# A change to a kernel

A Trainium2 kernel in raw Bass. Each change is traced through the code before it is run; then its result is given, and at the end why.

## The inputs

From the reference program:

~~~python
D_MODEL = 2048
BATCH = 1
SEQ = 256
DEPTH = 1
HEAD_DIM = 128
SB_HEADS = 8
DSA_HEADS = 8
IDX_HEADS = 16
IDX_DIM = 64
TOPK_MAX = 256
D_FF = 5632
CONV_WIDTH = 3
Q_BLOCK = 128
ROPE_THETA = 10000.0
NORM_EPS = 1e-6
N_MOD = 6
SB_WIDTH = SB_HEADS * HEAD_DIM
DSA_WIDTH = DSA_HEADS * HEAD_DIM
IDX_Q_WIDTH = IDX_HEADS * IDX_DIM
IN_SPLIT_SIZES = (SB_WIDTH, SB_WIDTH, SB_WIDTH, DSA_WIDTH, DSA_WIDTH, DSA_WIDTH,
                  IDX_Q_WIDTH, IDX_DIM, IDX_HEADS, D_MODEL, D_MODEL)
IN_WIDTH = 3 * SB_WIDTH + 3 * DSA_WIDTH + IDX_Q_WIDTH + IDX_DIM + IDX_HEADS + 2 * D_MODEL
N_META = 16
CONV_W = D_MODEL // 2
N_CONV_GROUPS = 16
CONV_K = 3
RWKV_W = D_MODEL // 2
HEAD_N = 64
N_RWKV_HEADS = RWKV_W // HEAD_N
DECAY_LORA = 96
AAA_LORA = 96
GATE_LORA = 256
FFN_K = 3
RMS_EPS = 1e-6
GN_EPS = 64e-5
DECAY_SCALE = math.exp(-0.5)
CONV_COLS = 3 * CONV_W
RWKV_COLS = 3 * RWKV_W + DECAY_LORA + AAA_LORA + GATE_LORA
IN_COLS = CONV_COLS + RWKV_COLS
def setup_inputs(seed=0):
    out = dict(first_inputs(seed))
    for name, value in second_inputs(seed + 1).items():
        if name != "x":
            out[name + "_2"] = value
    return out
def setup_inputs(seed=0):
    import zlib
    import numpy as np
    out = dict(_drawn_inputs(seed))
    spreads = {}
    factors = {'conv_b': 4.674,
     'w_decay_up_2': 8.0,
     'a_up_2': 3.4,
     'k_k_2': 8.0,
     'ln_x_w_2': 2.995,
     'ln_x_b_2': 7.735}
    for name, (base, spread) in spreads.items():
        noise = np.random.default_rng([zlib.crc32(name.encode()), seed]).standard_normal(out[name].shape)
        drawn = base * np.exp(spread * noise) if base else spread * noise
        out[name] = jnp.asarray(drawn.astype(out[name].dtype))
    for name, factor in factors.items():
        out[name] = (out[name] * factor).astype(out[name].dtype)
    return out
~~~

## The kernel

This version passes the check below. Parts that the changes do not touch are left out, as marked.

~~~python
import math
from contextlib import ExitStack
import numpy as np
import concourse.bass as bass
from concourse import mybir
F32 = mybir.dt.float32
F32R = mybir.dt.float32r
I32 = mybir.dt.int32
ACT = mybir.ActivationFunctionType
ALU = mybir.AluOpType
AX = mybir.AxisListType.X
P = 128
D = 2048
WORK = 18432
KD = D // P
T = 256
META = 16
NT = META + T
F = 5632
KF = F // P
HD = 128
IDX_HEADS = 16
IDX_D = 64
TOPK = 64
UNIT = 256
KH = KD // 2
SLOT = KH * UNIT
NSLOT = 4
LATE = 512
NLATE = 4 * D // LATE
LATE_AT = 448
SBUF_START = 16512
HALO = 2
MIX_AT = META - HALO
CONV_AT = MIX_AT - HALO
NMIX = NT - MIX_AT
NCONV = NT - CONV_AT
EPS = 1e-6
GN_EPS = 64e-5
DECAY_SCALE = math.exp(-0.5)
NEG = -1e30
UNSEEN = -1e38
TAKEN = -3e38
BIG = 1e30
C = 64
NG = 5
MID = C // 2
META_MID = META // 2
RH = 16
RN = 64
W = 1024
KW = W // P
LORA = 96
SB_OFF = 0
DSA_OFF = 3 * W
QI_OFF = 6 * W
KI_OFF = 7 * W
WI_OFF = KI_OFF + IDX_D
GATE_OFF = WI_OFF + IDX_HEADS
RW_OFF = 3 * W
LORA_OFF = RW_OFF + 3 * W
GD_OFF = LORA_OFF + 2 * LORA
PARAMS = [("c", KD), ("b_ada", 6 * KD), ("g_mix", KD), ("g_ffn", KD), ("g_final", KD),
          ("conv_w", 3 * 2 * KF), ("conv_b", 2 * KF),
          ("g_pre_mix", KD), ("g_post_mix", KD), ("g_pre_ffn", KD), ("g_post_ffn", KD),
          ("conv_w2", 3 * KW), ("mu_rkv", 3 * KW), ("mu_gd", 2), ("mu_wd", 1), ("mu_ad", 1),
          ("w0", KW), ("a0", KW), ("k_k", KW), ("k_a", KW), ("r_k", KW), ("ln_w", KW), ("ln_b", KW),
          ("conv_ffn", 3 * KF)]
LEVELS = [2, 4, 8, 16, 32]
META_LEVELS = 3
CONSTS = [("ident", P), ("tri", P), ("heads", P), ("past", 384), ("seen", 384), ("invf", 2), ("sign", 2), ("pick", 30),
          ("causal", P), ("first", C), ("first_turned", C), ("halves", C)] + [(f"level{b}", C) for b in LEVELS]
STREAM = [("ada", 1, 32, 4, 1), ("sb", 4, 6, 3, 1), ("ki", 1, 2, 2, 3), ("qi", 1, 8, 4, 1), ("dsa", 4, 6, 3, 1),
          ("merge", 8, 6, 3, 1), ("wo", 4, 4, 4, 1), ("up", 11, 8, 4, 1), ("down", 11, 4, 4, 1),
          ("rkv", 3, 8, 4, 1), ("lora", 1, 4, 4, 2), ("conv2", 4, 6, 3, 1),
          ("mix2", 2, 8, 4, 1), ("up2", 11, 8, 4, 1), ("down2", 11, 4, 4, 1)]
PLAN = {p[0]: p for p in STREAM}
AFTER = {a[0]: b[0] for a, b in zip(STREAM, STREAM[1:])}
CROSSED = ("up", "rkv", "up2")
def pair_of(phase, u, i):
    if phase in CROSSED and first(i) and u < 4:
        return u % 2, u // 2
    return u // 2, u % 2
def last_unit(phase, s, i):
    return 2 if phase in CROSSED and first(i) and s == 0 else 2 * s + 1
def offsets(table):
    at, where = 0, {}
    for name, width in table:
        where[name] = (at, at + width)
        at += width
    return where, at
def landed_before():
    count, before = [0] * NSLOT, {}
    for name, iters, units, slots, dmas in STREAM:
        before[name] = list(count)
        for s in range(slots):
            count[s] += 16 * dmas * iters * (units // slots)
    return before
def units_before():
    count, before = 0, {}
    for name, iters, units, _, _ in STREAM:
        if name != "ada":
            before[name] = count
            count += iters * units
    return before
def feature_major(w):
    return w.rearrange("(k p) n -> p k n", p=P)
def first(i):
    return isinstance(i, int) and i == 0
class Steps:
    def __init__(self, eng, sem):
        self.eng, self.sem, self.base, self.i, self.per, self.n = eng, sem, 0, 0, 0, 0
    def begin(self, i, per=None):
        if first(i) or (per is not None and self.per == 0):
            self.base, self.n = self.base + self.n, 0
        if first(i) and per is None:
            self.i, self.per = 0, 0
        else:
            self.i, self.per = i, self.n if per is None else per
        self.n = 0
    def end(self):
        assert self.per == 0 or self.n == self.per, (self.n, self.per)
    def settle(self):
        assert self.per == 0 and first(self.i), (self.per, self.i)
        self.base, self.n = self.base + self.n, 0
    def leave(self, count):
        self.base, self.i, self.per, self.n = self.base + count * self.per, 0, 0, 0
    def mark(self, ins):
        self.n += 1
        ins.then_inc(self.sem, 1)
    def wait(self):
        self.eng.wait_ge(self.sem, self.base + self.i * self.per + self.n)
    def __call__(self, ins):
        self.mark(ins)
        self.wait()
def repeat(eng, count, body):
    body(0)
    if count > 1:
        with eng.Fori(1, count) as i:
            body(i)
def rotated(eng, count, body):
    body(0, count == 1)
    if count > 2:
        with eng.Fori(1, count - 1) as i:
            body(i, False)
    if count > 1:
        body(count - 1, True)
def build(nc, A, out):
    before, unit0 = landed_before(), units_before()
    with ExitStack() as ctx:
        cursor = [SBUF_START]
        def sb(name, shape, dt=F32, at=None):
            where = cursor[0] if at is None else at
            t = nc.alloc_sbuf_tensor_at(name, shape, dt, offset=where, align_bytes=32)
            if at is None:
                cursor[0] += -(-4 * int(np.prod(shape[1:])) // 32) * 32
            return t
        def sem(name):
            return ctx.enter_context(nc.semaphore(name))
        bank = ctx.enter_context(nc.psum_tensor("bank", [P, 8, 512], F32))
        ring = sb("ring", [P, NSLOT, SLOT])
        whi_at = cursor[0]
# ... lines 163 to 233 left out
        hi_done, lo_done, used = sem("hi_done"), sem("lo_done"), sem("used")
        x_hi, x_lo = sem("x_hi"), sem("x_lo")
        tile_done = sem("tile_done")
        h_scaled, h_hi, h_lo, h_meta = sem("h_scaled"), sem("h_hi"), sem("h_lo"), sem("h_meta")
# ... lines 238 to 280 left out
        evac = {n: sem(f"{n}_evac") for n in ("ki", "qi", "up", "rkv", "lora", "conv2", "mix2", "up2")}
# ... lines 282 to 441 left out
        def _(sp):
# ... lines 443 to 503 left out
            phase("up", up_units("up", A["w_up"]))
            phase("down", row_units(A["w_down"]))
            w2 = A["w_in_2"]
            phase("rkv", halves_of("rkv", w2, lambda s: RW_OFF + s * UNIT, W))
# ... lines 508 to 524 left out
            phase("up2", up_units("up2", A["w_gate_up_2"]))
# ... lines 526 to 533 left out
        def square_tiles(n, ks, src, ready=None):
            for k in ks:
                if ready:
                    ready(k)
                squares_made["act"] += 1
                nc.scalar.activation(sq[:, k, 0:n], src(k), ACT.Square).then_inc(squared, 1)
        def load_root_table():
            n = norms["act"]
            nc.scalar.activation(root_table[:, n:n + 1], epsc[:, 0:1], ACT.Sqrt)
        def norm_root(act, n):
            norms["act"] += 1
            act.wait_ge(summed, norms["act"])
            nc.scalar.activation(rms[:, 0:n], bank[:, 0, 0:n], ACT.Sqrt, scale=1.0 / D, bias=epsc[:, 0:1]).then_inc(rooted, 1)
        def norm_pe(pe, n, free=None, free_squares=1, added=False):
            if free:
                pe.wait_ge(*free)
            made = squares_made["pe"]
            squares_made["pe"] += KD
            ks = [0] + list(range(KD // 2, KD)) if added else list(range(KD))
            for k in ks:
                pe.wait_ge(squared, made + max(KD // 2 + 1 if added else free_squares, k + 1))
                last = nc.tensor.matmul(bank[:, 0, 0:n], ones[:], sq[:, k, 0:n], start=k == 0, stop=k == KD - 1)
            last.then_inc(summed, 1)
        def norm_inverse(dve, n, step):
            norms["dve"] += 1
            dve.wait_ge(rooted, norms["dve"])
            step(nc.vector.reciprocal(rms[:, 0:n], rms[:, 0:n]))
        handed = {"act": 0, "dve": 0}
        def hand_act(n, shift=None):
            m = handed["act"]
            handed["act"] += 1
            for k in range(KD):
                nc.scalar.wait_ge(h_scaled, KD * m + k + 1)
                if shift is None:
                    ins = nc.scalar.activation(hhi[:, k, 0:n], hT[:, k, 0:n], ACT.Copy)
                else:
                    ins = nc.scalar.activation(hhi[:, k, 0:n], hT[:, k, 0:n], ACT.Identity, bias=shift[:, k:k + 1])
                ins.then_inc(h_hi, 1)
        def hand_dve(src, g, n, shift=None, beside=None):
            m = handed["dve"]
            handed["dve"] += 1
            lag = 3
            for at in range(KD + lag):
                if at < KD:
                    nc.vector.scalar_tensor_tensor(hT[:, at, 0:n], src[:, at, :], g[:, at:at + 1], rms[:, 0:n], ALU.mult, ALU.mult)\
                        .then_inc(h_scaled, 1)
                if beside:
                    beside(at)
                k = at - lag
                if k < 0:
                    continue
                nc.vector.wait_ge(h_hi, KD * m + k + 1)
                nc.vector.scalar_tensor_tensor(hlo[:, k, 0:n], hT[:, k, 0:n], 0.0 if shift is None else shift[:, k:k + 1],
                                               hhi[:, k, 0:n].bitcast(F32), ALU.add, ALU.subtract).then_inc(h_lo, 1)
        x1 = res[:, :, META:NT]
        h1 = (hhi[:, :, 0:T], hlo[:, :, 0:T])
        hx1 = hx[:, :, :, 0:T]
        @block.tensor
        def _(pe):
            pe.wait_ge(ones_set, 1)
            pe.wait_ge(consts_in, 16)
            norm_pe(pe, T)
            handed_on = [0]
            def keep_warm(b, count):
                for _ in range(count):
                    nc.tensor.matmul(bank[:, b, 0:T], ones[:], consts[:, 0:T], start=True, stop=True)
            def tile_handed(k):
                pe.wait_ge(h_lo, KD * (handed_on[0] - 1) + k + 1)
            def hand_over(quarter):
                pe.wait_ge(h_lo, KD * (handed_on[0] - 1) + (quarter + 1) * (KD // 4))
            for b in range(2):
                pe.wait_ge(ada_used, (b + 1) * KD)
                for m in range(KD):
                    last = nc.tensor.matmul(bank[:, 1, b * KD + m:b * KD + m + 1], acc[:, b, m * P:(m + 1) * P],
                                            ones[:, 0:1], start=True, stop=True)
                last.then_inc(ada_summed, 1)
            def late_sum(b):
                pe.wait_ge(late_used, b * KD + KD)
                for m in range(LATE // P):
                    col = b * (LATE // P) + (LATE_AT + m)
                    dst = bank[:, 7, col:col + 1] if isinstance(b, int) else bank[:, 7, bass.ds(col, 1)]
                    last = nc.tensor.matmul(dst, late_acc[:, m * P:(m + 1) * P], ones[:, 0:1], start=True, stop=True)
                last.then_inc(late_summed, 1)
            keep_warm(2, 10)
            phase_end(pe, 1)
            keep_warm(2, 10)
            phase_end(pe, 2, meet=False)
            handed_on[0] += 1
            def halves(quarter, k=KH):
                return range(quarter % 2 * (k // 2), (quarter % 2 + 1) * (k // 2))
            def project(phase, n, i, token_major, dst, between=None):
                for quarter in range(4):
                    half = quarter // 2
                    if first(i) and n == 0 and phase == "sb":
                        hand_over(quarter)
                    is_split(pe, phase, 2 * n + half, quarter % 2, i)
                    w = parts(half, KH, UNIT)
                    for t in range(2):
                        tt = slice(t * P, (t + 1) * P)
                        for k in halves(quarter):
                            kk_ = half * KH + k
                            to, start, stop = bank[:, dst, t * T:(t + 1) * T], kk_ == 0 and t == 0, half == 1 and k == KH - 1
                            if token_major:
                                a, b = [x[:, kk_, tt] for x in h1], [x[:, k, :] for x in w]
                            else:
                                a, b = [x[:, k, tt] for x in w], [x[:, kk_, :] for x in h1]
                            last = threefold(to, a, b, start, stop)
                    last.then_inc(used, 1)
                    if between:
                        between(quarter)
            def attend_values(e, probs):
                o = bank[:, 3, e * T:(e + 1) * T]
                nc.tensor.matmul(o, vS[:, 0, e * HD:(e + 1) * HD], probs[:, e, 0:T], start=True, stop=False)
                return nc.tensor.matmul(o[:, P:T], vS[:, 1, e * HD:(e + 1) * HD], probs[:, e, T:384], start=False, stop=True)
            def sb_scores(i):
                pe.wait_ge(q_read, i)
                pe.wait_ge(k_read, i)
                for e in range(2):
                    z = bank[:, 4 + e, :]
                    nc.tensor.matmul(z[:, 0:T], kT[:, e, 0:P], qT[:, e, :], start=True, stop=True)
                    nc.tensor.matmul(z[:, T:384], kT[:, e, P:T], qT[:, e, P:T], start=True, stop=True)\
                        .then_inc(z_done, 1)
            def sb_sums(i):
                for e in range(2):
                    pe.wait_ge(sp_done, i * 2 + (e - 1))
                    sp_ = s_e[:, e, :]
                    nc.tensor.matmul(bank[:, 6 + e, 0:T], const("tri"), sp_[:, 0:T], start=True, stop=False)
                    nc.tensor.matmul(bank[:, 6 + e, P:T], ones[:], sp_[:, T:384], start=False, stop=True)
                    nc.tensor.matmul(bank[:, 6 + e, T:384], const("tri"), sp_[:, T:384], start=True, stop=True)\
                        .then_inc(s_done, 1)
            def sb_values(i):
                pe.wait_ge(v_read, i)
                for e in range(2):
                    pe.wait_ge(w_done, i * 2 + (e - 1))
                    attend_values(e, s_f).then_inc(o_done, 1)
            def sb(i):
                if not first(i):
                    pe.wait_ge(q_read, i)
                project("sb", 0, i, False, 0)
                if not first(i):
                    sb_scores(i)
                    late_sum(i + -1)
                project("sb", 1, i, False, 1)
                if not first(i):
                    sb_sums(i)
                    pe.wait_ge(v_read, i)
                project("sb", 2, i, True, 2)
                if not first(i):
                    sb_values(i)
            repeat(pe, 4, sb)
            sb_scores(4)
            late_sum(3)
            for quarter in range(4):
                half = quarter // 2
                is_split(pe, "ki", half, quarter % 2, 0)
                w = [half_of(x, half, quarter % 2, KI_N).rearrange("p (k n) -> p k n", k=KH // 2) for x in (whi, wlo)]
                tiles_in = [(k, quarter * (KH // 2) + k) for k in range(KH // 2)]
                for k, kk_ in tiles_in:
                    threefold(bank[:, 0, 0:T], [x[:, k, 0:P] for x in w], [x[:, kk_, :] for x in h1], kk_ == 0, kk_ == KD - 1)
                for k, kk_ in tiles_in:
                    last = threefold(bank[0:IDX_HEADS, 0, T:2 * T], [x[:, k, P:144] for x in w], [x[:, kk_, :] for x in h1],
                                     False, kk_ == KD - 1)
                last.then_inc(used, 1)
            sb_sums(4)
            def head_dots(h):
                j, e = h // 2, 64 * (h % 2)
                pe.wait_ge(evac["ki"], 2)
                pe.wait_ge(evac["qi"], j + 1)
                if h == 0:
# ... lines 703 to 804 left out
                                                 [y[:, k, 0, :], y[:, k, 1, :]], k == 0 and t == 0, k == KW - 1)
                        last.then_inc(used, 1)
            repeat(pe, 8, merge)
            late_sum(NLATE - 1)
            phase_end(pe, 6, stands_for=4)
            def quarter_of_pair(phase, s, u, quarter, i, rhs, width, free, wide=False):
                half = quarter // 2
                is_split(pe, phase, u, quarter % 2, i)
                w = parts(u, KH, UNIT)
                by_tile = phase in CROSSED and first(i) and s == 0
                def product(t, k):
                    q = 2 * s + t
                    a, start, stop = [x[:, k, t * P:(t + 1) * P] for x in w], half == 0 and k == 0, half == 1 and k == KH - 1
                    x = rhs[:, half * KH + k]
                    if wide:
                        return twofold(q, a, x, start, stop)
                    return threefold(bank[:, q, 0:width], a, [x[:, 0, :], x[:, 1, :]], start, stop)
                if quarter == 0:
                    for t in range(2 if by_tile else 1):
                        free(2 * s + t)
                if by_tile:
                    for k in halves(quarter):
                        tile_handed(half * KH + k)
                        for t in range(2):
                            last = product(t, k)
                else:
                    for t in range(2):
                        if quarter == 0 and t:
                            free(2 * s + 1)
                        for k in halves(quarter):
                            last = product(t, k)
                last.then_inc(used, 1)
            def pair_of_tiles(phase, s, i, rhs, width, free, wide=False, between=None):
                for quarter in range(4):
                    quarter_of_pair(phase, s, 2 * s + quarter // 2, quarter, i, rhs, width, free, wide)
                    if between:
                        between(quarter)
            def token_sums(n):
                pe.wait_ge(tok_squared, KD * n)
                cols = slice(0 if n == 1 else MIX_AT, NT)
                for k in range(KD):
                    last = nc.tensor.matmul(bank[:, 6, cols], ones[:], tok_squares[:, k, cols], start=k == 0, stop=k == KD - 1)
                if n == 1:
                    for k in range(KD):
                        last = nc.tensor.matmul(bank[:, 7, 0:T], gf_squared[:, k:k + 1].to_broadcast([P, P]), tok_squares[:, k, META:NT],
                                                start=k == 0, stop=k == KD - 1)
                last.then_inc(tok_summed, 1)
            def linear(phase, src, free=None, sums=None):
                _, count, per, _, _ = PLAN[phase]
                def body(i):
                    def bank_free(q):
                        if not first(i):
                            if free:
                                free(i, q)
                            else:
                                pe.wait_ge(evac[phase], i * per + (q + 1 - per))
                    if first(i):
                        for u in range(4):
                            s, half = pair_of(phase, u, i)
                            for quarter in (2 * half, 2 * half + 1):
                                quarter_of_pair(phase, s, u, quarter, i, *src(s)[0:2], bank_free, src(s)[2])
                            if u == 2 and sums:
                                token_sums(sums)
                    for s in range(2 if first(i) else 0, per // 2):
                        pair_of_tiles(phase, s, i, *src(s)[0:2], bank_free, wide=src(s)[2])
                repeat(pe, count, body)
            def by_rows(phase):
                _, count, per, _, _ = PLAN[phase]
                def body(i):
                    for u in range(per):
                        pe.wait_ge(x_lo, x_number(phase, u, i) + 1)
                        b = [xs[:, u % 2, n, 0:T] for n in range(2)]
                        for h in range(2):
                            is_split(pe, phase, u, h, i)
                            for m in range(h * KW, (h + 1) * KW):
                                last = threefold(bank[:, m // 2, (m % 2) * T:(m % 2 + 1) * T],
                                                 [x[:, u % 2, m * P:(m + 1) * P] for x in (whi, wlo)], b,
                                                 first(i) and u == 0 and m % 2 == 0, False)
                            last.then_inc(used, 1)
                repeat(pe, count, body)
            by_rows("wo")
            phase_end(pe, 7, meet=False)
            norm_pe(pe, T, free=(tile_done, TOLD["wo"] + 2))
            keep_warm(1, 12)
            phase_end(pe, 8, meet=False)
            handed_on[0] += 1
            linear("up", lambda s: (hx1, T, True), free=lambda i, q: pe.wait_ge(joined, i * 8 + (q - 7)))
            phase_end(pe, 9)
            by_rows("down")
            phase_end(pe, 10, meet=False)
            phase_end(pe, 11, meet=False)
            phase_end(pe, 12, meet=False)
            handed_on[0] += 1
            linear("rkv", lambda s: (hx, NT, False), sums=1)
            phase_end(pe, 13, meet=False)
            for s in range(2):
                pair_of_tiles("lora", s, 0, hx, NT, lambda q: pe.wait_ge(evac["rkv"], 2 * KW + q + 1))
            phase_end(pe, 14, meet=False)
            def beside_conv2(k):
                if k == 5:
                    pe.wait_ge(kk_squared, 1)
                    pe.wait_ge(evac["rkv"], 3 * KW)
                    for j in range(KW):
                        last = nc.tensor.matmul(bank[0:RH, 6, 0:NT], pick_heads(j), squares[:, j, :], start=j == 0, stop=j == KW - 1)
                    last.then_inc(kk_summed, 1)
                if 7 <= k < 7 + 2 * KW:
                    n = k - 7
                    u, j = n // KW, n % KW
                    if n == 0:
                        pe.wait_ge(lora_landed, 32)
                        pe.wait_ge(lora_ready, 1)
                    elif n == 1:
                        pe.wait_ge(kk_floored, 1)
                    else:
                        pe.wait_ge(loraup_evac, n - 1)
                    nc.tensor.matmul(bank[:, 6 + (n + 1) % 2, 0:NT], ring[0:LORA, 3, u * W + j * P:u * W + (j + 1) * P],
                                     wdad[0:LORA, u, :], start=True, stop=True).then_inc(loraup_tiles, 1)
                if 24 <= k < 24 + KW:
                    j = k - 24
                    if j < 2:
                        pe.wait_ge(kk_inverse, 1)
                        pe.wait_ge(loraup_evac, 2 * KW)
                    else:
                        pe.wait_ge(kk_scaled, j - 1)
                    for e in range(2):
                        last = nc.tensor.matmul(bank[e * RN:(e + 1) * RN, 6 + j % 2, 0:NT],
                                                const("ident")[0:RH, 2 * j + e:2 * j + e + 1].to_broadcast([RH, RN]), per_head,
                                                start=True, stop=True)
                    last.then_inc(kk_spread, 1)
            for i in range(4):
                def conv_bank(q):
                    if i:
                        pe.wait_ge((b_copied, c_copied, x_read)[q // 2], i * 2 + (q % 2 - 1))
                    elif q < 4:
                        pe.wait_ge(evac["lora"], q + 1)
                    else:
                        pe.wait_ge(evac["rkv"], 2 * KW + q + 1)
                for s in range(3):
                    pair_of_tiles("conv2", s, i, hx[:, :, :, CONV_AT:NT], NCONV, conv_bank, between=lambda quarter: beside_conv2(12 * i + 4 * s + quarter))
            phase_end(pe, 15)
            rows = halves_of_p
            def mm(out_ap, a, b, start=True, stop=True):
                return nc.tensor.matmul(out_ap, a, b, start=start, stop=stop, skip_group_check=True)
            def stationary(src, pad, i, e, a, g):
                return pad[rows[e], i, :] if g == 0 else tiles[rows[e], src + i, a:a + C]
            def both(i, e, a, g):
                if g == 0:
                    return raM[rows[e], i, :, :].rearrange("p a t -> p (a t)")
                return tiles[rows[e], R_AT + i:A_AT + i + 1:A_AT - R_AT, a:a + C]
            def gram_nb(g):
                for j, i, c, e, s, a in combos(g):
                    o = bank[rows[s], 3 + j % 2, j // 2 * P:(j // 2 + 1) * P]
                    if g:
                        o = o.rearrange("p (a t) -> p a t", a=2)
                    last = mm(o, stationary(B_AT, bM, i, e, a, g), both(i, e, a, g))
                last.then_inc(nb_done, 1)
            def gram_kb(g):
                for j, i, c, e, s, a in combos(g):
                    o = bank[rows[s], 3 + j % 2, j // 2 * P:(j // 2 + 1) * P]
                    if g:
                        o = o.rearrange("p (a t) -> p a t", a=2)
                    last = mm(o, stationary(K_AT, kM, i, e, a, g), both(i, e, a, g))
                last.then_inc(kb_done, 1)
            def gram_nt(g, b0):
                for j, i, c, e, s, a in combos(g):
                    last = mm(bank[rows[s], b0 + j % 2, j // 2 * C:(j // 2 + 1) * C], stationary(A_AT, raM[:, :, 1, :], i, e, a, g),
                              stationary(B_AT, bM, i, e, a, g))
# ... lines 972 to 1134 left out
                xl(g)
            for g in range(1, NG):
                h, n = g - 1, g + 1
                more = n < NG
                widen(g, 0)
                after(h)
                deepen(g, 0)
                um(h)
                widen(g, 1)
                if h:
                    qt(h)
                deepen(g, 1)
                if h:
                    r2(h)
                widen(g, 2)
                sums(h)
                deepen(g, 2)
                if h:
                    pe.wait_ge(r2_ready, h)
                if more:
                    pe.wait_ge(feat_done, n + 1)
                    gram_nb(n)
                if h:
                    hop(h, 0)
                widen(g, 3)
                if more:
                    pe.wait_ge(nb_ready, n + 1)
                    gram_kb(n)
                deepen(g, 3)
                if h:
                    hop(h, 1)
                if more:
                    pe.wait_ge(kb_ready, n + 1)
                    gram_nt(n, 3)
                widen(g, 4)
                tokens_b(g)
                tokens_k(g)
                if h:
                    hop(h, 2)
                deepen(g, 4)
                tokens_v(g)
                tokens_a(g)
                if h:
                    carried(h)
                if more:
                    bonus(n)
            h = NG - 1
            after(h)
            um(h)
            qt(h)
            r2(h)
            sums(h)
            for n in range(3):
                hop(h, n)
            carried(h)
            phase_end(pe, 16)
            for j in range(KW):
                nc.tensor.matmul(bank[:, j, 0:NT], const("heads"), zr[:, j, :], start=True, stop=True).then_inc(mean_raw, 1)
            for j in range(KW):
                pe.wait_ge(y_squared, j + 1)
                nc.tensor.matmul(bank[:, j, 0:NT], const("heads"), kk[:, j, :], start=True, stop=True).then_inc(var_raw, 1)
            pe.wait_ge(gate_landed, 16)
            gup = ring[:, 3, 0:2 * W].rearrange("p (k n) -> p k n", k=2)
            for j in range(KW):
                pe.wait_ge(var_read, j + 1)
                products(bank[:, j, 0:NT], [(gup[:, k, j * P:(j + 1) * P], gd[:, k, :]) for k in range(2)]).then_inc(gate_tiles, 1)
            phase_end(pe, 17)
            def mix(i):
                for u in range(8):
                    pe.wait_ge(x_lo, x_number("mix2", u, i) + 1)
                    w = parts(u, 2, W)
                    for k in range(2):
                        is_split(pe, "mix2", u, k, i)
                        for m in range(KW):
                            if not first(i) and u == 0 and k == 0:
                                pe.wait_ge(evac["mix2"], i * KW + (m + 1 - KW))
                            last = threefold(bank[:, m, 0:NMIX], [x[:, k, m * P:(m + 1) * P] for x in w],
                                             [x[:, u % 2, k * NMIX:(k + 1) * NMIX] for x in (xhi, xlo)], u == 0 and k == 0,
                                             u == 7 and k == 1)
                        last.then_inc(used, 1)
            repeat(pe, 2, mix)
            phase_end(pe, 18, meet=False)
            norm_pe(pe, NMIX, free=(evac["mix2"], KW + 2), added=True)
            keep_warm(1, 12)
            phase_end(pe, 19, meet=False)
            phase_end(pe, 20, meet=False)
            handed_on[0] += 1
            linear("up2", lambda s: (hx[:, :, :, META - HALO:NT], T + HALO, False) if s % 2 == 0 else
                   (hx[:, :, :, META:NT], T, True), sums=2)
            phase_end(pe, 21)
            by_rows("down2")
            phase_end(pe, 22, meet=False)
            norm_pe(pe, T, free=(tile_done, TOLD["down2"] + 2), free_squares=2)
            phase_end(pe, 23)
        @block.scalar
        def _(act):
            step = Steps(act, act_step)
            act.wait_ge(params_in, 16)
            nc.scalar.activation(cact[:], param("c"), ACT.Silu).then_inc(cact_ready, 1)
            act.wait_ge(ones_set, 1)
            act.wait_ge(x_loaded, 16)
            load_root_table()
            square_tiles(T, range(KD), lambda k: x1[:, k, :])
            norm_root(act, T)
            ahead(round_unit, "ada", 0, True)
            phase_end(act, 1)
            hand_act(T, mod[:, 0, :])
            for n in range(4):
                act.wait_ge(angle_done, n + 1)
                dst = (tabs128[:, n % 2, 0:T], tabs64[:, n % 2, :])[n // 2]
                nc.scalar.activation(dst, turns[:, n, :], ACT.Sin).then_inc(sines, 1)
            phase_end(act, 2)
            def attended(i, o_sem, yT):
                act.wait_ge(o_sem, i * 2)
                nc.scalar.activation(tile(yT, i * 2 - 2), bank[:, 3, 0:T], ACT.Copy)
                nc.scalar.activation(tile(yT, i * 2 - 1), bank[:, 3, T:2 * T], ACT.Copy).then_inc(o_read, 1)
            def sb_softplus(i):
                for e in range(2):
                    act.wait_ge(zm_done, i * 2 + (e - 1))
                    step(nc.scalar.activation(s_b[:, e, :], s_a[:, e, :], ACT.Abs))
                    step(nc.scalar.activation(s_c[:, e, :], s_b[:, e, :], ACT.Exp, scale=-1.0))
                    nc.scalar.activation(s_d[:, e, :], s_c[:, e, :], ACT.Ln, bias=ones[:, 0:1]).then_inc(l_done, 1)
            def sb_weights(i):
                for e in range(2):
                    act.wait_ge(d_done, i * 2 + (e - 1))
                    nc.scalar.activation(s_f[:, e, :], s_b[:, e, :], ACT.Exp).then_inc(w_done, 1)
            def sb(i, last):
                if not first(i):
                    step.begin(i - 1, 4)
                round_unit("sb", 2, i)
                round_unit("sb", 3, i)
                if not first(i):
                    sb_softplus(i)
                round_unit("sb", 4, i)
                round_unit("sb", 5, i)
                if not first(i):
                    sb_weights(i)
                ahead(round_unit, "sb", i, last)
                if not first(i):
                    attended(i, o_done, yaT)
                    step.end()
            rotated(act, 4, sb)
            step.leave(3)
            sb_softplus(4)
            ahead(round_unit, "ki", 0, True)
            sb_weights(4)
            for u in range(2, 8):
                round_unit("qi", u, 0)
                if u == 3:
                    attended(4, o_done, yaT)
            def head_relus(h0, h1):
                for h in range(h0, h1):
                    act.wait_ge(dots_done, h + 1)
                    if h >= 2:
                        act.wait_ge(relu_used, h - 1)
                    nc.scalar.activation(relu[:, (h % 2) * 384:(h % 2 + 1) * 384], bank[:, dots_bank(h), 0:384], ACT.Relu,
                                         scale=IDX_D ** -0.5 * IDX_HEADS ** -0.5).then_inc(relu_done, 1)
            def dsa_exps(i):
                for e in range(2):
                    act.wait_ge(max_done, i * 2 + (e - 1))
                    nc.scalar.activation(s_b[:, e, 0:P], s_a[:, e, 0:P], ACT.Exp, bias=small[:, 8 * e:8 * e + 1],
                                         accum_out=small[:, 8 * e + 2:8 * e + 3])
                    nc.scalar.activation(s_b[:, e, P:384], s_a[:, e, P:384], ACT.Exp, bias=small[:, 8 * e + 1:8 * e + 2],
                                         accum_out=small[:, 8 * e + 3:8 * e + 4]).then_inc(exp_done, 1)
            def dsa_turned(i):
                for e in range(2):
                    act.wait_ge(turned, i * 2 + (e - 1))
# ... lines 1302 to 1365 left out
            round_half("up", 1, 0, 1)
# ... lines 1367 to 1369 left out
            def linear_act(phase, read, roots=None):
                _, count, per, _, _ = PLAN[phase]
                def body(i, last):
                    crossed = phase in CROSSED and first(i)
# ... lines 1374 to 1389 left out
            def up(s, i):
                if s == 0 and not first(i):
                    act.wait_ge(acted, i * 4)
                multiplied(act, "up", last_unit("up", s, i), i)
# ... lines 1394 to 1402 left out
                if s % 2:
                    for t in range(2):
                        act.wait_ge(evac["up"], i * 8 + (2 * s - 2 + t + 1))
                        nc.scalar.activation(sa[:, s - 1 + t, :], cv[:, 2 * s - 2 + t, 0:T], ACT.Silu).then_inc(silu_done, 1)
            linear_act("up", up)
# ... lines 1408 to 1433 left out
            hand_raw(TOLD["down"], lambda f: x1[:, f, :], behind_halo, twice_scaled, lambda: round_half("rkv", 1, 0, 1))
# ... lines 1435 to 1437 left out
            def rkv(s, i):
# ... lines 1439 to 1444 left out
            linear_act("rkv", rkv, roots=1)
# ... lines 1446 to 1567 left out
            def mix(i, last):
# ... lines 1569 to 1578 left out
                if last:
                    round_unit("up2", 0, 0)
                    round_half("up2", 1, 0, 0)
# ... lines 1582 to 1590 left out
            round_half("up2", 1, 0, 1)
# ... lines 1592 to 1595 left out
            def up2(s, i):
                if s == 0 and not first(i):
                    act.wait_ge(evac["up2"], i * 8)
# ... lines 1599 to 1603 left out
                else:
                    multiplied(act, "up2", last_unit("up2", s, i), i)
                    for t in range(2):
                        nc.scalar.activation(us[:, 2 * s + t, :], bank[:, 2 * s + t, T:2 * T], ACT.Copy).then_inc(rest2_copied, 1)
                    for t in range(2):
                        act.wait_ge(evac["up2"], i * 8 + (2 * s - 2 + t + 1))
                        nc.scalar.activation(sa[:, s - 1 + t, :], cv[:, 2 * s - 2 + t, 0:T], ACT.Silu).then_inc(silu2_done, 1)
            linear_act("up2", up2, roots=2)
# ... lines 1612 to 1620 left out
        def _(dve):
# ... lines 1622 to 1909 left out
            rest_half("up", 1, 0, 0)
            norm_inverse(dve, T, step)
            phase_end(dve, 7, meet=False)
            hand_dve(x1, gain[:, 1, :], T, mod[:, 3, :], lambda at: rest_half("up", 1, 0, 1) if at == 6 else None)
            phase_end(dve, 8)
            def linear_dve(phase, read, inverses=None):
                _, count, per, _, _ = PLAN[phase]
                def body(i, last):
                    step.begin(i)
                    crossed = phase in CROSSED and first(i)
# ... lines 1920 to 1937 left out
            def up(s, i):
                for t in range(2):
# ... lines 1940 to 1949 left out
                    nc.vector.scalar_tensor_tensor(c[:, 2:T], b[:, 0:T - 2], pcol("conv_w", f), c[:, 2:T],
                                                   ALU.mult, ALU.add).then_inc(evac["up"], 1)
                if s % 2:
                    for t in range(2):
                        dve.wait_ge(silu_done, i * 4 + (s - 1 + t + 1))
                        dve.wait_ge(evac["up"], i * 8 + (2 * s + t + 1))
                        nc.vector.tensor_tensor(tile(actT, i * 4 + (s - 1 + t)), sa[:, s - 1 + t, :],
                                                cv[:, 2 * s + t, 0:T], ALU.mult).then_inc(acted, 1)
            linear_dve("up", up)
# ... lines 1959 to 1979 left out
            for at in range(KD + 3):
                if at == 0:
                    first_half_read(dve, "down")
                if at == KW:
                    rest_half("rkv", 1, 0, 0)
# ... lines 1985 to 1990 left out
                if at == KW + 3:
                    rest_half("rkv", 1, 0, 1)
# ... lines 1993 to 2010 left out
            def scale_tokens(dst, src, f, waits=True):
                if waits:
                    dve.wait_ge(evac["rkv"], f - 1)
# ... lines 2014 to 2017 left out
            def rkv(s, i):
                multiplied(dve, "rkv", last_unit("rkv", s, i), i)
                for q in (2 * s, 2 * s + 1):
                    scale_tokens(zt[:, q % 2, :], bank[:, q, 0:NT], i * 8 + q, waits=not (first(i) and s == 0))
                for q in (2 * s, 2 * s + 1):
                    f = i * 8 + q
                    shift(tile(zr, f), zt[:, q % 2, :], pcol("mu_rkv", f), f, evac["rkv"])
# ... lines 2025 to 2030 left out
            linear_dve("rkv", rkv, inverses=1)
# ... lines 2032 to 2302 left out
            def mix(i, last):
# ... lines 2304 to 2315 left out
                if last:
                    rest_unit("up2", 0, 0)
                    rest_half("up2", 1, 0, 0)
# ... lines 2319 to 2329 left out
            def add_mixed(at):
# ... lines 2331 to 2342 left out
                if at == 8:
                    rest_half("up2", 1, 0, 1)
# ... lines 2345 to 2350 left out
            def up2(s, i):
                if s % 2 == 0:
                    multiplied(dve, "up2", last_unit("up2", s, i), i)
                    for t in range(2):
                        q = 2 * s + t
                        if not first(i):
                            dve.wait_ge(evac["up2"], i * 8 + (q - 7))
# ... lines 2358 to 2365 left out
                    for t in range(2):
                        q = 2 * s + t
                        nc.vector.scalar_tensor_tensor(cv[:, q, 0:T], cv[:, q + 2, 0:T], pcol("conv_ffn", 4 * i + (s + t)),
                                                       cv[:, q, 0:T], ALU.mult, ALU.add).then_inc(evac["up2"], 1)
                else:
                    for t in range(2):
# ... lines 2372 to 2377 left out
                        nc.vector.tensor_tensor(tile(actT, i * 4 + (s - 1 + t)), sa[:, s - 1 + t, :],
                                                us[:, q, :], ALU.mult).then_inc(evac["up2"], 1)
            linear_dve("up2", up2, inverses=2)
# ... lines 2381 to 2504 left out
~~~

## The check

Each version is built for the chip and then run in the instruction-level simulator with its race detector on. The run must end, and the outputs must be finite and agree with the reference within bounds. A version can fail by a data race, a semaphore race, a deadlock, NaN or inf, wrong values, a read of memory that it has not written, or a refusal by the build. The simulator fills memory that was never written with NaN and refuses most reads of bytes that still belong to an earlier tile.

## Change 1, to the kernel above

~~~diff
--- before.py
+++ after.py
@@ -76,7 +76,7 @@
           ("mix2", 2, 8, 4, 1), ("up2", 11, 8, 4, 1), ("down2", 11, 4, 4, 1)]
 PLAN = {p[0]: p for p in STREAM}
 AFTER = {a[0]: b[0] for a, b in zip(STREAM, STREAM[1:])}
-CROSSED = ("up", "rkv", "up2")
+CROSSED = ()
 def pair_of(phase, u, i):
     if phase in CROSSED and first(i) and u < 4:
         return u % 2, u // 2
~~~

### Trace

1. The diff has one hunk: `CROSSED = ("up", "rkv", "up2")` becomes `CROSSED = ()`. Every printed test `phase in CROSSED` is now false. The places touched are `pair_of`, `last_unit`, `by_tile` in `quarter_of_pair`, and `crossed` in `linear_act` and `linear_dve`. They concern banks 0 to 3, the unit order of the weight ring, the counts taken by `multiplied`, the `h_lo` waits of the tensor queue, and what the left-out bodies of `linear_act` and `linear_dve` do under `crossed`. No shape changes.

2. `pair_of` for first(i), u = 0..3. Before: (0,0), (1,0), (0,1), (1,1). After: (0,0), (0,1), (1,0), (1,1). In `linear`, u=0 runs quarters 0,1 of pair 0, u=1 runs quarters 2,3 of pair 0, then u=2,3 do pair 1. Each bank still starts at `half == 0 and k == 0` and stops at `half == 1 and k == KH - 1`. Accumulation in banks 0 to 3 stays whole.

3. `last_unit` for s=0: before 2, after 1. Pair 0 now ends with unit 1, so the readers' threshold matches the new order. Pair 1 keeps unit 3. Does the loader deliver units in the same order? `up_units`, `halves_of` and their column choice are in left-out lines; if they use `pair_of`, they follow. No finding rests on this.

4. `token_sums` for "rkv" still runs after u == 2, in banks 6 and 7, while pairs 0 and 1 hold banks 0 to 3. First use of those two banks by pair 3 comes later on the same queue. That placement does not clash with the new order of units.

5. Bank freeing at first(i): `bank_free` does nothing when first(i), so the loop `for t in range(2 if by_tile else 1)` and the later `free(2 * s + 1)` have no effect in that trip. The else branch frees bank 2s+1 before t=1 in later trips, as those trips already did.

6. The waits inside the branch that is now dead are next:
`for k in halves(quarter): tile_handed(half * KH + k)`.
`tile_handed` is `pe.wait_ge(h_lo, KD * (handed_on[0] - 1) + k + 1)`. For "up", handed_on is 2, so the first wait was h_lo >= 17, and across units 0 to 2 the waits reached 32. The else branch contains no wait on `h_lo`. Does another wait on the tensor queue cover the activation tiles?

7. Candidates before the first "up" matmul: `by_rows("wo")`, `phase_end(pe, 7, meet=False)`, `norm_pe(pe, T, ...)`, `keep_warm(1, 12)`, `phase_end(pe, 8, meet=False)`. `norm_pe` waits on `squared`, which precedes the root and the scaling. The body of `phase_end` is left out, yet phase 2 ends with the same `meet=False` and "sb" follows with `hand_over(quarter)`, an explicit wait on `h_lo`; so this form is not the handover of the tiles. Also the vector queue reaches `phase_end(dve, 8)` only after all of `hand_dve`.

8. `is_split(pe, "up", 0, 0, 0)` waits on the weight split. Could that imply the tiles? Unit 1's first half is split by `rest_half("up", 1, 0, 0)`, before `norm_inverse(dve, T, step)`; unit 0 comes earlier in the same sequence of units. Unit 1's second half is split at `at == 6`, when k = 3 is next to be handed. So no split wait for unit 0 or unit 1 implies that tiles 0 to 15 are in place.

9. First trip by hand: unit 0, quarter 0, t = 0, k = 0..3 reads `rhs[:, 0..3]` of `hx1`, the pair of `hhi` and `hlo`. The writers are `hand_act`-style activations into `hhi` (h_hi) and the `scalar_tensor_tensor` into `hlo` with `.then_inc(h_lo, 1)`. These come after the root and reciprocal; the matmuls can issue straight after `keep_warm`. The Trainium skill's overview page says that engines run in parallel and synchronise only through semaphores. Nothing orders the read with the write.

10. "rkv" and "up2" lose the same waits: `phase_end(pe, 12, meet=False)` and `phase_end(pe, 20, meet=False)` are each followed directly by `linear`. "lora" and "conv2" come later and never waited themselves.

11. Could a hang come first? The non-crossed paths of the left-out `linear_act` and `linear_dve` bodies might round unit 1 in a way that disagrees with the early halves; that cannot be settled from the printed lines. The tensor queue's missing wait is met at the first unit of "up", ahead of such bodies. Older contents of tiles 0 to 3 of `hx`, which the first quarter reads, were written in phase 2, so stale finite values rather than unwritten bytes are the natural content there.

12. Forecast: unordered tensor reads of `hx` against scalar and vector writes, in "up" first, on every schedule. Wrong values would accompany it, but the detector should meet the race first.

Verdict before the run: it fails with a data race (chance of passing: 4 in 100).

### Result

The version failed with a data race.

~~~text
RaceCondition: Single-core race (core 0)
READ(hx_53) without proper synchronization with prior op WRITE(hx_53) which is DVE instruction #947, but this READ is only synchronized with DVE instructions through #940.
Prior Instruction I-16833 : DVE TensorScalarPtr wait:S[h_hi]>=17 out=[dt.float32r@hx_53_set+272:[[8704, 128], [1, 256]]] in=[dt.float32@hraw_54_set+272:[[8704, 128], [1, 256]], dt.float32@mod_62_set+48:[[96, 128], [1, 1]], dt.float32@hx_53_set:[[8704, 128], [1, 256]]] op0=AluOpType.add reverse0=False op1=AluOpType.subtract reverse1=False apply_transpose=False is_tensor_scalar_addr=False is_scalar_tensor_tensor=True is_tensor_tensor_scan=False negate_second_output=False  update:S[h_lo]++1
Current Instruction I-4258 :  PE Matmult wait:S[lo_done]>=245 out=[dt.float32@bank_set:[[4096, 128], [1, 512]]] in=[dt.float32r@hx_53_set:[[8704, 128], [272, 2], [1, 256]], dt.float32r@whi_50_set:[[4096, 128], [1, 128]]] start_tensor_calc=True stop_tensor_calc=False tile_size=(128, 128) tile_position=(0, 0) 
~~~

## Trying a fix

Steps 6 and 9 found it: DVE #947 writes tile 0 of `hlo` under `h_hi`>=17, while the PE read waits only on `lo_done`>=245 and is synchronized with DVE only through #940. All three `linear` phases need `h_lo` waits; token sums should follow pair 0's last unit, now 1.

~~~diff
--- before.py
+++ after.py
@@ -863,6 +863,8 @@
                             s, half = pair_of(phase, u, i)
                             for quarter in (2 * half, 2 * half + 1):
+                                if s == 0:
+                                    hand_over(quarter)
                                 quarter_of_pair(phase, s, u, quarter, i, *src(s)[0:2], bank_free, src(s)[2])
-                            if u == 2 and sums:
+                            if u == last_unit(phase, 0, i) and sums:
                                 token_sums(sums)
                     for s in range(2 if first(i) else 0, per // 2):
~~~

`hand_over` waits for `h_lo` 20, 24, 28 and 32 in "up", exactly the four tiles that each quarter of pair 0 reads; "rkv" and "up2" get the same. Token sums after unit 1 are not held back by unit 2 while readers of pair 0 want the root. The remaining risk is the left-out split order in `linear_act` and `linear_dve`, or a `tok_squared` count that arrives late; either would show as a deadlock. Passing is more likely than not. Chance of passing: 72 in 100.

The patched version produced NaN or inf.

~~~text
NonfiniteError: squares_68 has 10327 nonfinite elements, 29.66164981617647%
~~~

### A second try, on top of the first

The `hx_53` race is gone; the first patch fell short of a second fault that it had hidden. The message reports 10327 nonfinite elements in `squares_68`, 29.66 % of 34816, that is one [128, 272] tile. `squares` feeds the per-head sums in `beside_conv2`, after "rkv". An ordinary normalised product hardly overflows a square, so its input likely lacks a proper token scale. `CROSSED = ()` also cleared `crossed` in `linear_act` and `linear_dve`. Their left-out bodies likely tie the first trip's early splits, and the root and inverse of `roots=1` and `inverses=1`, to that flag. A repair can keep that reader schedule while `pair_of` and `last_unit` keep the plain order. Naming the three phases at both flags does it. Token sums return to `u == 2`, the place which that schedule was built for.

~~~diff
--- before.py
+++ after.py
@@ -866,5 +866,5 @@
                                     hand_over(quarter)
                                 quarter_of_pair(phase, s, u, quarter, i, *src(s)[0:2], bank_free, src(s)[2])
-                            if u == last_unit(phase, 0, i) and sums:
+                            if u == 2 and sums:
                                 token_sums(sums)
                     for s in range(2 if first(i) else 0, per // 2):
@@ -1373,5 +1373,5 @@
                 _, count, per, _, _ = PLAN[phase]
                 def body(i, last):
-                    crossed = phase in CROSSED and first(i)
+                    crossed = phase in ("up", "rkv", "up2") and first(i)
                     if crossed:
                         for u in range(2, 5):
@@ -1919,5 +1919,5 @@
                 def body(i, last):
                     step.begin(i)
-                    crossed = phase in CROSSED and first(i)
+                    crossed = phase in ("up", "rkv", "up2") and first(i)
                     if crossed:
                         for u in range(2, 5):
~~~

With the flag true, both reader queues run the first trip as in the passing kernel, where unit 2 had to be split before pair 0 was read. Pair 0 now waits for unit 1 only, which comes earlier, so no new cycle of waits is expected. The `hand_over` waits stay. The risk lies in left-out lines: the loader may not follow `pair_of`, or the flag may not govern the token scale. A pass is somewhat more likely than not. Chance of passing: 62 in 100.

The patched version passed the check.

The patch cures the race: `hand_over` puts `h_lo` waits before all reads of pair 0. Each quarter now waits for four tiles before its first product, where `tile_handed` waited for one; `by_tile` stays dead. The `crossed` lines of the readers leave the change. They were a guess at left-out bodies, and no run separates them from the return to `u == 2`, so "token sums should follow pair 0's last unit" is unproven. The first patch had itself moved the token sums to unit 1, so it may have made the nonfinite values; that they come from a fault which the race had hidden is unproven too. The first try expected a further fault to show as a deadlock, but the run ended in nonfinite values. The patched version was not run on a chip.

## Why change 1 failed

A read of `hx` by the tensor queue must come behind a wait that covers the writes of each tile it takes; in this kernel that wait is on the vector queue's `h_lo` count. Before the change `tile_handed(half * KH + k)`, reached only through `by_tile`, gave that wait to pair 0, and pair 1 came behind it on the same queue.

The empty list also governs a second matter. `linear_act` and `linear_dve` set `crossed` from it, so all the queues that share a first trip must keep schedules that fit one another. With the `h_lo` waits in place, `crossed` still false and the token sums moved to unit 1, the run ended in nonfinite values; the mechanism lies in left-out bodies and is not settled. The run that passed restored `crossed` and returned the token sums to `u == 2` together.

The Trainium skill's overview page says that engines run in parallel and synchronise only through semaphores, so a chip could multiply stale activations too (not run).

The trace in hindsight. The forecast was right. Step 6 decided it, by finding the `h_lo` waits in the branch that died; step 9 placed the first bad read at tile k = 0 of "up". Steps 3 and 11 leaned on left-out lines, as did step 7 for the body of `phase_end` and step 9 for the scalar writer of `hhi`. The result settles the doubt of steps 7 and 8: neither `phase_end` nor the split wait covers the tile. Step 10's loss of the same waits in "rkv" and "up2" is sound by the code but no run shows it alone; the patched version gives the waits back through `hand_over`. Step 11's doubt about the uncrossed paths of `linear_act` and `linear_dve` stays open: once the race was gone, nonfinite values showed, but the first patch had also moved the token sums, and no run tells the two apart. Step 4's placement of the token sums passed only together with the restored `crossed` lines.

To carry over. When a change empties a list that selects a code path, list the semaphore waits that exist only inside that path, and for each find another wait on the same engine that covers the same work of the other engine before the first access that the lost wait guarded. Then list each other queue that tests the same list, and check that its schedule still fits.
